# A change to a kernel

A Trainium2 kernel in raw Bass. Each change is traced through the code before it is run; then its result is given, and at the end why.

## The inputs

From the reference program:

~~~python
D_MODEL = 2048
BATCH = 1
SEQ = 256
DEPTH = 1
CHUNK = 64
MIX_WIDTH = D_MODEL
POOL_WIDTH = MIX_WIDTH // 2
POOL_WINDOWS = (2, 4, 8, 16)
POOL_GROUP = POOL_WIDTH // len(POOL_WINDOWS)
HGRN_WIDTH = MIX_WIDTH - POOL_WIDTH
HGRN_HEAD_DIM = 128
HGRN_HEADS = HGRN_WIDTH // HGRN_HEAD_DIM
IN_WIDTH = POOL_WIDTH + 4 * HGRN_WIDTH
D_FF = 4 * D_MODEL
EPS = 1e-6
GRID_W = 64
CTX_LEN = 256
N_MIXERS = 3
N_MOD = 6
NEG_INF = -1e30
D_FF_2 = 5632
FFN_CONV = 3
CHUNK_2 = 128
A_WIDTH = 2 * D_MODEL
A_GROUPS = 16
NA_HEADS = 16
NA_HEAD_DIM = D_MODEL // NA_HEADS
NA_KH_MAX = 8
NA_KW = 16
RNN_WIDTH = D_MODEL
RNN_HEADS = 16
RNN_HEAD_DIM = RNN_WIDTH // RNN_HEADS
RNN_CONV = 4
RG_C = 8.0
N_A_LAYERS = (DEPTH + N_MIXERS - 1) // N_MIXERS
N_B_LAYERS = (DEPTH + N_MIXERS - 2) // N_MIXERS
N_C_LAYERS = (DEPTH + N_MIXERS - 3) // N_MIXERS
_drawn_inputs = setup_inputs
def setup_inputs(seed=0):
    out = dict(first_inputs(seed))
    for name, value in second_inputs(seed + 1).items():
        if name != "x":
            out[name + "_2"] = value
    return out
def setup_inputs(seed=0):
    import zlib
    import numpy as np
    out = dict(_drawn_inputs(seed))
    spreads = {}
    factors = {'pool_b': 4.947,
     'ada_b_2': 2.673,
     'ffn_conv_b_2': 7.666,
     'a_g_v_2': 3.61,
     'a_b_s_2': 2.764}
    for name, (base, spread) in spreads.items():
        noise = np.random.default_rng([zlib.crc32(name.encode()), seed]).standard_normal(out[name].shape)
        drawn = base * np.exp(spread * noise) if base else spread * noise
        out[name] = jnp.asarray(drawn.astype(out[name].dtype))
    for name, factor in factors.items():
        out[name] = (out[name] * factor).astype(out[name].dtype)
    return out
~~~

## The kernel

This version passes the check below. Parts that the changes do not touch are left out, as marked.

~~~python
import concourse.bass as bass
from concourse import mybir
from contextlib import ExitStack
F32 = mybir.dt.float32
F32R = mybir.dt.float32r
I32 = mybir.dt.int32
ACT = mybir.ActivationFunctionType
ALU = mybir.AluOpType
AX = mybir.AxisListType
P = 128
T = 256
D = 2048
KT = D // P
NC = 512
MT = NC // P
UK = 2
UW = UK * NC
RING = 4
# ... lines 19 to 22 left out
HEADS = 8
HD = 128
POOLT = 8
WINDOWS = (2, 4, 8, 16)
PAD = 16
# ... lines 28 to 32 left out
G_MLP = 14
G_AV = G_MLP + 32
G_AU = G_AV + 8
G_FF = G_AU + 16
# ... lines 37 to 44 left out
H_A, H_F = 16, 24
S_X, S_MIX, S_X1, S_MLP, S_X2, S_ATT, S_END = range(7)
SQ_MIX, SQ_MLP = 4, 16
ROW_MIX, ROW_MLP, ROW_END, ROW_GATE, ROW_GATE2 = range(5)
def first_unit(j):
    return j * GU if j <= G_DT else G_DT * GU + (j - G_DT) * DTU
# ... lines 51 to 57 left out
def build(nc, xt, wstream, astream, cT, adab, gains, rows, gvrow, cwp, bsp, wsT, poolw, poolp, lbl, masks, corr,
          eye_in, out):
    ctx = ExitStack()
    with ctx:
        ctx.enter_context(nc.sbuf_tensor("slab", [P, SPAN // 4], F32))
# ... lines 63 to 69 left out
        def place(name, offset, shape, dt=F32):
            return nc.alloc_sbuf_tensor_at(name, shape, dt, offset=offset)
        sem = lambda n: ctx.enter_context(nc.semaphore(n))
        KB = 1024
        raw = place("raw", region(16 * KB), [P, RING, UW])
        whi = place("whi", region(16 * KB), [P, RING, UW], F32R)
        wlo = place("wlo", region(16 * KB), [P, RING, UW], F32R)
        xs = place("xs", region(32 * KB), [P, KT, 2 * T], F32R)
        o_hs = region(32 * KB)
        hs = place("hs", o_hs, [P, KT, 2 * T], F32R)
        x = place("x", region(16 * KB), [P, 2, D])
        o_v = region(32 * KB)
        o_out = region(16 * KB)
        o_ada = region(16 * KB)
# ... lines 84 to 89 stand in the diff
        wide = place("wide", o_vs, [P, 2 * NC])
        vs = place("vs", o_vs, [P, 2, NC])
        acc = place("acc", o_out, [P, 2, D])
        ws = place("ws", o_out, [P, 16, P])
# ... lines 94 to 103 left out
        fg = place("fg", o_v, [P, HEADS, T])
        sgt = place("sgt", o_v, [P, 2, HEADS * HD])
        qq = place("qq", o_v + 8 * KB, [P, HEADS, T])
        mixf = place("mixf", o_v + 8 * KB, [P, HEADS, T])
        vv = place("vv", o_v + 16 * KB, [P, 2, HEADS * HD])
# ... lines 109 to 115 left out
        PW = PAD + T
        uu = place("uu", o_out, [P, POOLT, PW])
# ... lines 118 to 127 left out
        gain = place("gain", region(4 * 64), [P, 4, KT])
        cw = place("cw", region(2 * FF2T * 4 * 4), [P, 2 * FF2T, 4])
        bs = place("bs", region(64), [P, 16])
        ab = place("ab", region(4 * 64), [P, 4, KT])
        mod = place("mod", region(4 * 64), [P, 4, KT])
        sc_c = place("sc_c", region(64), [P, KT])
        geff = place("geff", region(64), [P, KT])
        asum = place("asum", region(64), [P, KT])
        eye = place("eye", region(512), [P, P])
        ones = place("ones", region(512), [P, P])
# ... lines 138 to 142 left out
        ssq = place("ssq", region(7 * 32), [P, 7, 2, 4])
        var = place("var", region(64), [P, 7, 2])
        sd = place("sd", region(64), [P, 7, 2])
        rs = place("rs", region(64), [P, 7, 2])
# ... lines 147 to 153 left out
        cf = place("cf", o_vs + 3 * KB + 512, [P, KT])
        bank = [ctx.enter_context(nc.psum_tensor(f"bank{i}", [P, NC], F32)) for i in range(4)]
        mis = [ctx.enter_context(nc.psum_tensor(f"mis{i}", [P, NC], F32)) for i in range(4)]
# ... lines 157 to 162 stand in the diff
        gv_arrived = sem("gv_arrived")
        row_arrived = [sem(f"row_arrived{i}") for i in range(5)]
        out_sent = sem("out_sent")
        hi_ready = sem("hi_ready")
        lo_ready = sem("lo_ready")
        unit_used = sem("unit_used")
        bank_free = sem("bank_free")
# ... lines 170 to 189 left out
        var_ready = sem("var_ready")
        sd_ready = sem("sd_ready")
        rs_ready = sem("rs_ready")
# ... lines 193 to 198 stand in the diff
        mix_hi = sem("mix_hi")
        mix_lo = sem("mix_lo")
        h_sg = sem("h_sg")
# ... lines 202 to 222 left out
        ms_ready = sem("ms_ready")
# ... lines 224 to 238 left out
        def tiles(ap):
            return ap.rearrange("p (a t) -> p a t", a=2)
        def evac_at(j):
            return G_OUT * GU + 12 if j == G_OUT else first_unit(j) + units_of(j)
        block = ctx.enter_context(nc.Block())
        @block.sync
        def _(sp):
            def unit(n):
                if n >= RING:
                    sp.wait_ge(lo_ready, n - RING + 1)
                sp.dma_start(raw[:, n % RING, :], wstream[n:n + 1, :, :].rearrange("o p w -> p (o w)")
                             ).then_inc(raw_arrived[n % RING], 16)
            def ada(k):
                if k >= 2:
                    sp.wait_ge(ada_used, k - 1)
                sp.dma_start(aring[:, k % 2, :], astream[k:k + 1, :, :].rearrange("o p w -> p (o w)")
                             ).then_inc(ada_arrived[k % 2], 16)
            def row(r, dst):
                sp.dma_start(dst[:, :], rows[r:r + 1, :].to_broadcast([P, D])).then_inc(row_arrived[r], 16)
            def spatial_part(g):
# ... lines 259 to 272 stand in the diff
                unit(n)
                m = n - RING
                j, i = (m // GU, m % GU) if m < G_DT * GU else (G_DT, GU)
                if n == 78:
                    sp.wait_ge(h_sc, 18)
                    sp.wait_ge(p_d, 1)
                    row(ROW_MIX, gmix)
                if n == G_MLP * GU + RING:
                    sp.wait_ge(mix_lo, 8)
# ... lines 282 to 286 left out
                if n == (G_AV + 2) * GU:
                    sp.wait_ge(xs_lo, 24)
# ... lines 289 to 293 left out
                if G_AU <= j < G_FF and (j - G_AU) % 8 < 4 and i == 3 and g < 7:
                    sp.wait_ge(vs_ready, g + 1)
# ... lines 296 to 300 left out
            sp.wait_ge(out_act, 1)
            sp.dma_start(out[:, 0, 0:3 * NC], acc[:, 0, 0:3 * NC]).then_inc(out_sent, 16)
            sp.wait_ge(out_dve, 1)
            sp.dma_start(out[:, :, 3 * NC:], acc[:, :, 3 * NC:]).then_inc(out_sent, 16)
            sp.wait_ge(out_dve, 2)
            sp.dma_start(out[:, 1, 0:3 * NC], acc[:, 1, 0:3 * NC]).then_inc(out_sent, 16)
            sp.wait_ge(out_sent, 48)
        @block.tensor
        def _(pe):
            def feature_unit(kt0, n, first, last, pb):
                pe.wait_ge(lo_ready, n + 1)
                slot = n % RING
                for k in range(UK):
                    for m in range(MT):
# ... lines 315 to 321 left out
                        mm = pe.matmul(o, wlo[:, slot, c], h, start=False, stop=sp_, skip_group_check=True)
                mm.then_inc(unit_used, 1)
            def token_unit(src, kt0, n, first, last, pb):
                pe.wait_ge(lo_ready, n + 1)
                slot = n % RING
                for k in range(UK):
                    c = slice(k * NC, (k + 1) * NC)
                    for b in range(2):
# ... lines 330 to 334 left out
                        mm = pe.matmul(o, h, wlo[:, slot, c], start=False, stop=last and k == UK - 1)
                mm.then_inc(unit_used, 1)
            def group(j, src, token=True, wait=None, between=None):
                n, units = first_unit(j), units_of(j)
                if j >= 2:
                    pe.wait_ge(bank_free, 2 * j - 2)
                for u in range(units):
                    if wait:
                        pe.wait_ge(*wait(u))
                    if token:
                        token_unit(src, UK * u, n + u, u == 0, u == units - 1, 2 * (j % 2))
                    else:
                        feature_unit(UK * u, n + u, u == 0, u == units - 1, 2 * (j % 2))
# ... lines 348 to 360 stand in the diff
                        mm = pe.transpose(o, src, eye[:, :])
                mm.then_inc(xt_done, 1)
            def normed(z):
                def wait(u):
                    return xs_lo, 8 * z + u + 1
# ... lines 366 to 374 left out
            def hidden_to_features(hg, pair):
                pe.wait_ge(tok_ready, hg + 1)
                for m in range(MT):
                    for b in range(2):
                        mm = pe.transpose(mis[pair + m // 2][:, (m % 2) * T + b * P:(m % 2) * T + (b + 1) * P],
                                          t1[:, b, m * P:(m + 1) * P], eye[:, :])
                    if m % 2:
                        mm.then_inc(tr_done, 1)
            def ada_columns(c0):
                for c in range(c0, c0 + 8):
                    mm = pe.transpose(mis[c // MT][:, (c % MT) * P:(c % MT + 1) * P], aacc[:, c * P:(c + 1) * P],
                                      eye[:, :])
                mm.then_inc(ada_sum, 1)
            def ada_row(v):
                pe.wait_ge(ada_used, (v + 1) * ADA_PER_VEC)
                for c in range(4):
                    mm = pe.matmul(mis[c][:, :], ones[:, :], aacc[:, c * NC:(c + 1) * NC], start=True, stop=True)
                mm.then_inc(ada_sum, 2)
            def level(hf, l):
# ... lines 394 to 398 left out
                if LEVELS[l] == 128:
                    for h in range(4):
                        mm = pe.matmul(b[:, h * P:(h + 1) * P], kl[:, i, h * T:h * T + P],
                                       qe[:, i, h * P:(h + 1) * P], start=True, stop=True)
                else:
                    for s in range(8):
                        h, tt = s // 2, s % 2
                        mm = pe.matmul(b[:, s * 64:(s + 1) * 64],
                                       kl[:, i, h * T + tt * P:h * T + (tt + 1) * P],
                                       qe[:, i, s * 64:(s + 1) * 64], start=True, stop=True)
                mm.then_inc(h_sc, 1)
            def diagonal(hf):
# ... lines 411 to 413 left out
                for s in range(8):
                    h, tt = s // 2, s % 2
                    mm = pe.matmul(mis[2 + tt][:, h * P:(h + 1) * P], kk[:, h * T + tt * P:h * T + (tt + 1) * P],
                                   qq[:, 4 * hf + h, tt * P:(tt + 1) * P], start=True, stop=True)
                mm.then_inc(h_sc, 1)
            def weigh():
                pe.wait_ge(h_evac, half_level(1, len(LEVELS)) + 1)
                pe.wait_ge(bank_free, 12)
                for hh in range(HEADS):
# ... lines 423 to 427 left out
                    mm = pe.matmul(mis[2 + hf][:, c], sc[:, hf, 1, h, :], v[1], start=False, stop=True)
                mm.then_inc(h_o, 1)
            def pool():
                pe.wait_ge(p_d, 1)
                pe.wait_ge(h_oc, 1)
                for e in range(POOLT):
                    for k in range(2):
                        mm = pe.matmul(mis[e // 2][:, (e % 2) * T:(e % 2 + 1) * T],
                                       pw[:, 2 * (e // 2) + k, (e % 2) * P:(e % 2 + 1) * P],
                                       uu[:, 2 * (e // 2) + k, PAD:], start=k == 0, stop=k == 1)
                mm.then_inc(p_mm, 1)
            def heads_to_features(hf):
                pe.wait_ge(h_y, hf + 1)
                pe.wait_ge(mix_t, 4)
                for hh in range(4 * hf, 4 * hf + 4):
                    for b in range(2):
                        mm = pe.transpose(mis[hh // 2][:, (hh % 2) * T + b * P:(hh % 2) * T + (b + 1) * P],
# ... lines 445 to 452 stand in the diff
                work[(2 + (l + 5) // 8, (l + 5) % 8)] = (0, l)
                work[(4 + (l + 5) // 8, (l + 5) % 8)] = (1, l)
            for j in range(G_OUT):
# ... lines 456 to 461 stand in the diff
                    if (j, u) == (6, 1):
                        weigh()
                    if (j, u) == (8, 5):
# ... lines 465 to 467 left out
                group(j, xs, token=j in (4, 5, 8, 9), wait=normed(0), between=between)
            for i in range(2 * GU):
                g, u = i // (GU // 2) % 2, i % (GU // 2) + i // GU * (GU // 2)
                if u == 0:
                    pe.wait_ge(bank_free, 2 * (G_OUT + g) - 2)
# ... lines 473 to 480 left out
            for q in range(4):
                for p in range(4):
# ... lines 483 to 492 left out
                    group(j, xs, wait=normed(1), between=between)
# ... lines 494 to 513 left out
            def spatial(g):
# ... lines 515 to 517 left out
                for b in range(2):
                    for s in range(2):
                        mm = pe.matmul(mis[b][:, s * T:(s + 1) * T], ws[:, 2 * g + s, :], vs[:, b, s * T:(s + 1) * T],
# ... lines 521 to 546 left out
            for c in range(3):
                ups = 8 if c < 2 else 6
                for p in range(ups):
                    group(G_FF + 12 * c + p, xs, token=False, wait=normed(3),
# ... lines 551 to 554 left out
        def _(act):
# ... lines 556 to 563 left out
            def square_sum(dst, src, total):
                if squares[0]:
                    act.wait_ge(sq_step, squares[0])
                squares[0] += 1
                act.activation(dst, src, ACT.Square, accum_out=total).then_inc(sq_step, 1)
            def split(n):
                if n >= UNITS:
                    return
                slot = n % RING
                act.wait_ge(raw_arrived[slot], 16 * (n // RING + 1))
                if n >= RING:
                    act.wait_ge(unit_used, n - RING + 1)
                act.activation(whi[:, slot, :], raw[:, slot, :], ACT.Copy).then_inc(hi_ready, 1)
            def body(j, evac, after=None, done=0, last=True):
                units = units_of(j)
                for i in range(units):
                    if i == units - 1 and evac:
                        evac()
                    if i >= done and (last or i < units - 1):
                        split(first_unit(j) + RING + i)
                    if after:
                        after(i)
            def sqrt_table():
                act.activation(cell(), one[:, :], ACT.Sqrt)
            def sums_read(s):
                act.activation(cell(), one[:, :], ACT.Copy).then_inc(ss_ready, 1)
            def root(s):
                act.wait_ge(var_ready, s + 1)
                act.activation(sd[:, s, :], var[:, s, :], ACT.Sqrt, bias=eps[:, :], scale=1.0 / D
                               ).then_inc(sd_ready, 1)
            def feature_tmp(z, i):
                act.wait_ge(xt_done, 8 * z + i + 1)
                if i >= 2:
# ... lines 597 to 617 stand in the diff
                    if first:
                        first(i)
                    if 2 <= i < 2 + RING:
                        split(first_unit(j) + RING + i - 2)
            def hidden_hi(hg, tile, pair):
                for m in range(2):
# ... lines 624 to 633 stand in the diff
                    act.wait_ge(h_ff, 1)
                act.activation(sgf[:, :], fg[:, 4 * hf:4 * hf + 4, :], ACT.Sigmoid).then_inc(h_sg, 1)
            def logs(hf):
# ... lines 637 to 643 left out
            def bounds():
                act.activation(sc_c[:, :], cf[:, :], ACT.Sigmoid).then_inc(silu_e, 1)
# ... lines 646 to 652 left out
            def head_roots(hf):
                act.wait_ge(h_ss, hf + 1)
                h4 = slice(4 * hf, 4 * hf + 4)
                act.activation(hv[:, :, h4], hv[:, :, h4], ACT.Sqrt, bias=eps[:, :], scale=1.0 / HD).then_inc(h_sd, 1)
            def mix_pool():
                for i in range(4):
                    act.wait_ge(mix_t, i + 1)
                    act.activation(hs[:, 2 * i:2 * i + 2, 0:T], mixf[:, 2 * i:2 * i + 2, :], ACT.Copy
                                   ).then_inc(mix_hi, 1)
            def mix_heads(i):
                act.wait_ge(h_tr, i + 1)
                for k in range(2):
                    hh = 2 * i + k
                    ins = act.activation(hs[:, 8 + hh, 0:T], mis[i][:, k * T:(k + 1) * T], ACT.Copy,
                                         scale=pp[:, 2, hh:hh + 1])
# ... lines 668 to 691 stand in the diff
                        if l == 0:
                            prep(hf)
                        if l == 1:
                            logs(hf)
                        if 2 <= l <= len(LEVELS) + 1:
                            exps(hf, l - 2)
                    if (j, i) == (6, 3):
                        act.wait_ge(h_o, 1)
                        for c in range(4):
                            ins = act.activation(oo[:, c // 2, (c % 2) * NC:(c % 2 + 1) * NC], mis[c][:, :], ACT.Copy)
                        ins.then_inc(h_oc, 1)
                    if (j, i) == (8, 7):
                        mix_pool()
                    if (j, i) == (9, 1):
                        head_squares(0)
                    if (j, i) == (9, 2):
                        head_roots(0)
                    if (j, i) == (9, 7):
                        mix_heads(0)
                        mix_heads(1)
# ... lines 712 to 726 stand in the diff
                for b in range(2):
                    square_sum(t0[:, b, :], bank[2 * (j % 2) + b][:, :], ssq[:, S_MIX, b, g:g + 1])
                if g == 3:
                    sums_read(S_MIX)
            for g in range(4):
                def after(i, g=g):
                    i += g * GU
                    if i == 0:
                        head_squares(1)
                    if i == 1:
                        head_roots(1)
                    if i == 5:
                        mix_heads(2)
                        mix_heads(3)
                    if i == 11:
                        mix_squares(0)
# ... lines 743 to 749 stand in the diff
            def relu2(j, hg):
                act.wait_ge(unit_used, evac_at(j))
                if hg:
                    act.wait_ge(tr_done, 2 * hg)
                for b in range(2):
                    act.activation(t0[:, b, :], bank[2 * (j % 2) + b][:, :], ACT.Relu, scale=rs[:, S_X1, b:b + 1]
                                   ).then_inc(bank_free, 1)
                for b in range(2):
                    act.wait_ge(bank_free, 2 * j + b + 1)
                    ins = act.activation(t1[:, b, :], t0[:, b, :], ACT.Square)
# ... lines 760 to 766 left out
            for q in range(4):
                for p in range(4):
                    j, hg = G_MLP + 8 * q + p, 4 * q + p
                    def after(i, j=j, p=p, hg=hg):
                        if j == G_MLP and i in (4, 5):
                            x_squares(S_X1, i - 4)
                            if i == 5:
                                sums_read(S_X1)
                        if j == G_MLP and i == 6:
                            root(S_X1)
                            act.wait_ge(rs_ready, S_X1 + 1)
                        if i == 3 and p:
                            hidden_hi(hg - 1, 4 * (p - 1), 2 * ((hg - 1) % 2))
                    body(j, lambda: relu2(j, hg), after=after, done=RING if j == G_MLP else 0)
                for g in range(4):
                    def after(i, q=q, g=g):
                        if i == 3 and g == 0:
                            hidden_hi(4 * q + 3, 12, 2)
                        if q == 3 and g == 3 and i == 5:
                            sqrt_table()
# ... lines 787 to 797 left out
            def gelu_v(j, g):
                act.wait_ge(unit_used, evac_at(j))
                for b in range(2):
                    dst = vtok[:, b, g * NC:(g + 1) * NC]
# ... lines 802 to 822 left out
            for half in range(2):
                for p in range(4):
                    g = 4 * half + p
                    body(G_AU + 8 * half + p, lambda: gelu_u(G_AU + 8 * half + p, g),
                         after=lambda i: hidden_hi(H_A + g - 1, 4 * (p - 1), 2) if i == 3 and p else None)
                for g in range(4):
                    def after(i, g=g):
                        if i == 3 and g == 0:
                            hidden_hi(H_A + 4 * half + 3, 12, 2)
                        if half and g == 3 and i == 5:
                            sqrt_table()
                    body(G_AU + 8 * half + 4 + g, (lambda g=g: gated_squares(S_ATT, g, 0)) if half else None,
                         after=after, last=not (half and g == 3))
# ... lines 836 to 871 left out
                    def after(i, g=g):
                        if c == 2 and g == 3 and i == 2:
                            sqrt_table()
# ... lines 875 to 905 left out
        def _(dve):
# ... lines 907 to 911 left out
            def split(n):
                if n >= UNITS:
                    return
                slot = n % RING
                dve.wait_ge(hi_ready, n + 1)
                dve.tensor_tensor(wlo[:, slot, :], raw[:, slot, :], whi[:, slot, :].bitcast(F32), ALU.subtract
                                  ).then_inc(lo_ready, 1)
            def ada(k):
# ... lines 920 to 926 left out
                dve.scalar_tensor_tensor(out=a, in0=aring[:, k % 2, :], scalar=sc_c[:, kt:kt + 1], in1=a,
                                         op0=ALU.mult, op1=ALU.add).then_inc(ada_used, 1)
            def body(j, evac, after=None, done=0, last=True):
                units = units_of(j)
                for i in range(units):
                    if i == units - 1 and evac:
                        evac()
                    if i >= done and (last or i < units - 1):
                        split(first_unit(j) + RING + i)
                    if (k := ada_tile(j, i)) is not None:
                        ada(k)
                    if after:
                        after(i)
            def ada_take(v):
# ... lines 941 to 945 left out
                dve.tensor_tensor(mod[:, v, :], asum[:, :], ab[:, v, :], ALU.add).then_inc(ada_read, 1)
# ... lines 947 to 953 left out
            def variance(s, w):
                dve.wait_ge(ss_ready, s + 1)
                dve.tensor_reduce(var[:, s, :], ssq[:, s, :, 0:w], AX.X, ALU.add).then_inc(var_ready, 1)
            def inverse(s):
                dve.wait_ge(sd_ready, s + 1)
                dve.reciprocal(rs[:, s, :], sd[:, s, :]).then_inc(rs_ready, 1)
                dve.wait_ge(rs_ready, s + 1)
            def normalised(z, s, i):
                if i >= 3:
                    dve.wait_ge(xt_done, 8 * z + i - 2)
                for b in range(2):
                    ins = dve.tensor_scalar(xn[:, i % 3, b, :], x[:, b, i * T:(i + 1) * T], rs[:, s, b:b + 1], None,
                                            ALU.mult)
                ins.then_inc(xn_ready, 1)
            def normed_sum(s, c, w):
                for b in range(2):
                    o = x[:, b, c:c + w]
                    ins = dve.scalar_tensor_tensor(out=o, in0=acc[:, b, c:c + w], scalar=rs[:, s, b:b + 1], in1=o,
                                                   op0=ALU.mult, op1=ALU.add)
                return ins
            def features_lo(z, i):
# ... lines 975 to 987 stand in the diff
                        split(first_unit(j) + RING + i - 2)
            def hidden_lo(hg, tile, pair):
                for m in range(2):
                    dve.wait_ge(hid_hi, 2 * hg + m + 1)
                    c = slice(tile + 2 * m, tile + 2 * m + 2)
                    dve.tensor_tensor(hs[:, c, T:2 * T], tiles(mis[pair + m][:, :]), hs[:, c, 0:T].bitcast(F32),
                                      ALU.subtract).then_inc(hid_lo, 1)
            def prep(hf):
# ... lines 996 to 998 left out
                link(dve.tensor_scalar(kk[:, :], sgf[:, :], -1.0, 1.0, ALU.mult, ALU.add))
# ... lines 1000 to 1015 left out
            def operands(hf, l):
# ... lines 1017 to 1023 left out
                dve.tensor_tensor(qe[:, i % 2, :].rearrange("p (n m) -> p n m", m=m), halves(qh, m)[:, :, 1, :], e[:, 1],
                                  ALU.mult).then_inc(h_ops, 1)
# ... lines 1026 to 1082 left out
            def gate_heads(hf):
                c = slice(hf * NC, (hf + 1) * NC)
                dve.wait_ge(bank_free, 2 * (8 + hf) + 2)
                dve.wait_ge(h_oc, 1)
                dve.tensor_tensor(oo[:, :, c], oo[:, :, c], sgt[:, :, c], ALU.mult).then_inc(h_og, 1)
# ... lines 1088 to 1109 left out
            def bounds():
                dve.wait_ge(mix_arrived, 16 * 5)
                link(dve.tensor_tensor(lbm[:, :], lb2[:, 0, :], lb2[:, 1, :], ALU.max))
                link(dve.tensor_tensor(lb2[:, 0, :], lb2[:, 0, :], lbm[:, :], ALU.subtract))
                dve.tensor_tensor(lb2[:, 1, :], lb2[:, 1, :], lbm[:, :], ALU.subtract).then_inc(lb_s, 1)
                dve.wait_ge(silu_e, 1)
                link(dve.tensor_tensor(sc_c[:, :], sc_c[:, :], cf[:, :], ALU.mult))
# ... lines 1117 to 1119 left out
                link(dve.tensor_tensor(lbt[:, :], lb2[:, 0, :], lbm[:, :], ALU.mult))
                link(dve.tensor_scalar(oml[:, :], lbt[:, :], -1.0, 1.0, ALU.mult, ALU.add))
            dve.memset(ones[:, :], 1.0)
            dve.memset(eps[:, :], EPS)
            dve.memset(one[:, :], 1.0).then_inc(cst, 1)
# ... lines 1125 to 1136 stand in the diff
                        l = (j - j0) * 8 + i
                        if l == 0:
                            prep(hf)
                        if l == 1:
                            sums(hf)
                        if 2 <= l <= len(LEVELS) + 1:
# ... lines 1143 to 1148 stand in the diff
                        dve.wait_ge(h_sc, 18)
                        dve.memset(uu[:, :, 0:PAD], 0.0)
                        link(dve.memset(sa[:, :, 0:PAD], 0.0))
                        dve.memset(sb_[:, :, 0:PAD], 0.0).then_inc(ms_ready, 1)
                    if (j, i) in ((8, 0), (8, 1), (8, 2)):
                        pooled(i)
                    if (j, i) == (8, 7):
                        pool_out()
                    if (j, i) == (9, 0):
                        pool_lo()
                        gate_heads(0)
                    if (j, i) == (9, 1):
                        head_sums(0)
                    if (j, i) == (9, 2):
                        norm_heads(0)
# ... lines 1164 to 1170 stand in the diff
                    dve.wait_ge(sq_step, SQ_MIX + 2 * g + b + 1)
                    dve.tensor_tensor(acc[:, b, g * NC:(g + 1) * NC], bank[2 * (j % 2) + b][:, :],
                                      gmix[:, g * NC:(g + 1) * NC], ALU.mult).then_inc(bank_free, 1)
            for g in range(4):
                def after(i, g=g):
                    i += g * GU
                    if i == 0:
                        gate_heads(1)
                        head_sums(1)
                    if i == 1:
                        norm_heads(1)
                    if i == 5:
                        heads_lo(2)
                        heads_lo(3)
                    if i == 11:
                        dve.wait_ge(row_arrived[ROW_MIX], 16)
                        take_mix(0)
                body(G_OUT + g, (lambda g=g: take_mix(g)) if g else None, after=after, last=g < 3)
            variance(S_MIX, 4)
# ... lines 1190 to 1196 stand in the diff
                dve.wait_ge(unit_used, evac_at(j))
                for b in range(2):
                    o = acc[:, b, g * NC:(g + 1) * NC]
                    if q:
                        ins = dve.tensor_tensor(o, bank[2 * (j % 2) + b][:, :], o, ALU.add)
                    else:
                        ins = dve.tensor_copy(o, bank[2 * (j % 2) + b][:, :])
                    ins.then_inc(bank_free, 1)
            def take_mlp(j, g):
                dve.wait_ge(unit_used, evac_at(j))
                for b in range(2):
                    o = acc[:, b, g * NC:(g + 1) * NC]
                    dve.tensor_tensor(o, bank[2 * (j % 2) + b][:, :], o, ALU.add).then_inc(y_ready, 1)
                for b in range(2):
                    o = acc[:, b, g * NC:(g + 1) * NC]
                    dve.wait_ge(sq_step, SQ_MLP + 2 * g + b + 1)
                    dve.tensor_tensor(o, o, gmlp[:, g * NC:(g + 1) * NC], ALU.mult).then_inc(bank_free, 1)
            for q in range(4):
                for p in range(4):
                    j, hg = G_MLP + 8 * q + p, 4 * q + p
                    def after(i, j=j, p=p, hg=hg):
                        if j == G_MLP and i == 5:
                            variance(S_X1, 2)
                        if j == G_MLP and i == 6:
                            inverse(S_X1)
                        if i == 3 and p:
                            hidden_lo(hg - 1, 4 * (p - 1), 2 * ((hg - 1) % 2))
                    body(j, None, after=after, done=RING if j == G_MLP else 0)
                for g in range(4):
                    j = G_MLP + 8 * q + 4 + g
                    def after(i, q=q, g=g):
                        if i == 3 and g == 0:
                            hidden_lo(4 * q + 3, 12, 2)
                        if g == 3 and i == 5:
                            ada_take(q)
                            if q == 3:
                                dve.wait_ge(ada_read, 4)
                                dve.wait_ge(row_arrived[ROW_MLP], 16)
                                dve.scalar_tensor_tensor(out=geff[:, :], in0=mod[:, 1, :], scalar=1.0, in1=gain[:, 2, :],
                                                         op0=ALU.add, op1=ALU.mult)
# ... lines 1237 to 1240 left out
            dve.wait_ge(bank_free, 2 * G_AV)
# ... lines 1242 to 1249 left out
            features(2, lambda i: normalised(2, S_X2, i), G_AV,
                     first=lambda i: split(first_unit(G_AV) + RING - 1) if i == 0 else None)
# ... lines 1252 to 1290 left out
                    def after(i, p=p, g=g):
                        if i == 0:
                            scaled_v(g)
                        if i == 1 and not g:
                            gate_take(4, gate2, ROW_GATE)
                        if i == 3 and p:
                            hidden_lo(H_A + g - 1, 4 * (p - 1), 2)
# ... lines 1298 to 1300 left out
                    def after(i, g=g):
                        if i == 3 and g == 0:
                            hidden_lo(H_A + 4 * half + 3, 12, 2)
                        if half == 0 and g == 3 and i == 7:
                            gate_take(5, gate5, ROW_GATE2)
# ... lines 1306 to 1354 left out
                    def after(i, g=g):
                        if c == 2 and g and i == 1:
                            dve.wait_ge(gx_ready, 8 + 2 * g)
                            for b in range(2):
                                k = slice((g - 1) * NC, g * NC)
                                dve.tensor_tensor(acc[:, b, k], x[:, b, k], gend[:, k], ALU.mult)
# ... lines 1361 to 1405 left out
    adab = get("ada_b_2")[0].reshape(6, D)
    def cols(v):
        return v.reshape(-1, P).T
    gains = np.stack([cols(get("norm_mix_pre")[0]), cols(get("norm_mlp_pre")[0]), cols(get("norm_g_2")[0, 0]),
                      cols(get("norm_g_2")[0, 1])], axis=1)
    rows = np.stack([get("norm_mix_post")[0], get("norm_mlp_post")[0], get("final_g_2"), adab[2], adab[5]])
    cw = np.stack([cols(get("ffn_conv_w_2")[0, i]) for i in range(3)] + [cols(get("ffn_conv_b_2")[0])], axis=2)
# ... lines 1413 to 1445 left out
        args.append(nc.dram_tensor(name, a.shape, mybir.dt.from_np(a.dtype), kind="ExternalInput").ap())
# ... lines 1447 to 1450 left out
~~~

## The check

Each version is built for the chip and then run in the instruction-level simulator with its race detector on. The run must end, and the outputs must be finite and agree with the reference within bounds. A version can fail by a data race, a semaphore race, a deadlock, NaN or inf, wrong values, a read of memory that it has not written, or a refusal by the build. The simulator fills memory that was never written with NaN and refuses most reads of bytes that still belong to an earlier tile.

## Change 1, to the kernel above

~~~diff
--- before.py
+++ after.py
@@ -84,6 +84,8 @@
         o_vs = region(4 * KB)
         o_t = region(10 * KB)
         xn = place("xn", o_t, [P, 3, 2, T])
+        rsw = place("rsw", o_t, [P, 2, P])
+        rsb = place("rsb", o_t + KB, [P, T])
         t0 = place("t0", o_t + 2 * KB, [P, 2, NC])
         t1 = place("t1", o_t + 6 * KB, [P, 2, NC])
         gvb = place("gvb", o_t, [P, NC])
@@ -157,6 +159,7 @@
         raw_arrived = [sem(f"raw_arrived{i}") for i in range(RING)]
         ada_arrived = [sem(f"ada_arrived{i}") for i in range(2)]
         x_arrived = [sem(f"x_arrived{i}") for i in range(4)]
+        first_arrived = sem("first_arrived")
         par_arrived = sem("par_arrived")
         mix_arrived = sem("mix_arrived")
         ws_arrived = sem("ws_arrived")
@@ -193,6 +196,9 @@
         xn_ready = sem("xn_ready")
         xt_done = sem("xt_done")
         tm_ready = sem("tm_ready")
+        rsw_ready = sem("rsw_ready")
+        rsb_made = sem("rsb_made")
+        rsb_ready = sem("rsb_ready")
         xs_hi = sem("xs_hi")
         xs_lo = sem("xs_lo")
         mix_t = sem("mix_t")
@@ -259,14 +265,20 @@
                 sp.dma_start(ws[:, 2 * g:2 * g + 2, :], wsT[:, 2 * g:2 * g + 2, :]).then_inc(ws_arrived, 16)
             def gv_part(g):
                 sp.dma_start(gvb[:, :], gvrow[0:1, g * NC:(g + 1) * NC].to_broadcast([P, NC])).then_inc(gv_arrived, 16)
-            for i in range(4):
-                b, h = i % 2, i // 2
-                sp.dma_start(x[:, b, h * 1024:(h + 1) * 1024], xt[:, b, h * 1024:(h + 1) * 1024]
-                             ).then_inc(x_arrived[i], 16)
-            for dst, src in ((gain, gains), (cf, cT), (eye, eye_in), (cw, cwp), (ab, adab), (bs, bsp)):
+            def x_half(h):
+                for b in range(2):
+                    sp.dma_start(x[:, b, h * 1024:(h + 1) * 1024], xt[:, b, h * 1024:(h + 1) * 1024]
+                                 ).then_inc(x_arrived[2 * h + b], 16)
+            for dst, src in ((eye, eye_in), (gain, gains)):
+                sp.dma_start(dst[:], src).then_inc(first_arrived, 16)
+            x_half(0)
+            unit(0)
+            unit(1)
+            x_half(1)
+            for n in range(2, RING):
+                unit(n)
+            for dst, src in ((cf, cT), (cw, cwp), (ab, adab), (bs, bsp)):
                 sp.dma_start(dst[:], src).then_inc(par_arrived, 16)
-            for n in range(RING):
-                unit(n)
             for dst, src in ((pw, poolw), (pp, poolp), (lb2, lbl), (mk, masks), (cor, corr)):
                 sp.dma_start(dst[:], src).then_inc(mix_arrived, 16)
             for n in range(RING, UNITS):
@@ -348,13 +360,19 @@
                     if between:
                         between(u)
             def to_features(z, i):
-                pe.wait_ge(xn_ready, 8 * z + i + 1)
-                if i >= 4:
-                    pe.wait_ge(tm_ready, 8 * z + i - 3)
+                if z == 0:
+                    for b in range(2):
+                        pe.wait_ge(x_arrived[2 * (i // 4) + b], 16)
+                else:
+                    pe.wait_ge(xn_ready, 8 * (z - 1) + i + 1)
+                if i >= 4 and z < 2:
+                    pe.wait_ge(xs_lo, 8 * z + i - 3)
+                elif i >= 4:
+                    pe.wait_ge(tm_ready, 8 * (z - 2) + i - 3)
                 for k in range(2):
                     for b in range(2):
                         o = mis[i % 4][:, k * T + b * P:k * T + (b + 1) * P]
-                        if z == 1:
+                        if z < 2:
                             src = x[:, b, (2 * i + k) * P:(2 * i + k + 1) * P]
                         else:
                             src = xn[:, i % 3, b, k * P:(k + 1) * P]
@@ -445,8 +463,13 @@
                                           oo[:, b, hh * P:(hh + 1) * P], eye[:, :])
                     if hh % 2:
                         mm.then_inc(h_tr, 1)
+            def rs_row():
+                pe.wait_ge(rsw_ready, 1)
+                for b in range(2):
+                    mm = pe.matmul(mis[3][:, b * P:(b + 1) * P], rsw[:, b, :], eye[:, :], start=True, stop=True)
+                mm.then_inc(rsb_made, 1)
             pe.wait_ge(cst, 1)
-            pe.wait_ge(par_arrived, 16 * 6)
+            pe.wait_ge(first_arrived, 32)
             enter(0)
             work = {}
             for l in range(9):
@@ -456,6 +479,8 @@
                 def between(u, j=j):
                     if j == 0:
                         entering(0)(u)
+                        if u == 7:
+                            rs_row()
                     if (j, u) in work:
                         hf, l = work[(j, u)]
                         level(hf, l) if l < len(LEVELS) else diagonal(hf)
@@ -597,21 +622,26 @@
                     act.wait_ge(xs_lo, 8 * z + i - 1)
                 for k in range(2):
                     t = 2 * i + k
-                    src, dst = mis[i % 4][:, k * T:(k + 1) * T], t1[:, i % 2, k * T:(k + 1) * T]
-                    if z == 0:
-                        ins = act.activation(dst, src, ACT.Copy, scale=gain[:, 0, t:t + 1])
-                    elif z == 1:
-                        ins = act.activation(dst, src, ACT.Copy, scale=gain[:, 1, t:t + 1])
-                    else:
-                        ins = act.activation(dst, src, ACT.Identity, scale=geff[:, t:t + 1],
-                                             bias=mod[:, 2 * (z - 2), t:t + 1])
+                    ins = act.activation(t1[:, i % 2, k * T:(k + 1) * T], mis[i % 4][:, k * T:(k + 1) * T], ACT.Identity,
+                                         scale=geff[:, t:t + 1], bias=mod[:, 2 * (z - 2), t:t + 1])
                 ins.then_inc(tm_ready, 1)
+            def scaled_features(z, j, after):
+                for i in range(8):
+                    act.wait_ge(xt_done, 8 * z + i + 1)
+                    for k in range(2):
+                        t = 2 * i + k
+                        ins = act.activation(xs[:, t, 0:T], mis[i % 4][:, k * T:(k + 1) * T], ACT.Copy,
+                                             scale=gain[:, z, t:t + 1])
+                    ins.then_inc(xs_hi, 1)
+                    after(i)
+                    if 2 <= i < 2 + RING:
+                        split(first_unit(j) + RING + i - 2)
             def features(z, j, first=None):
                 feature_tmp(z, 0)
                 for i in range(8):
                     if 0 < i < 7:
                         feature_tmp(z, i + 1)
-                    act.wait_ge(tm_ready, 8 * z + i + 1)
+                    act.wait_ge(tm_ready, 8 * (z - 2) + i + 1)
                     act.activation(xs[:, 2 * i:2 * i + 2, 0:T], tiles(t1[:, i % 2, :]), ACT.Copy).then_inc(xs_hi, 1)
                     if i == 0:
                         feature_tmp(z, 1)
@@ -624,10 +654,6 @@
                     act.wait_ge(tr_done, 2 * hg + m + 1)
                     act.activation(hs[:, tile + 2 * m:tile + 2 * m + 2, 0:T], tiles(mis[pair + m][:, :]), ACT.Copy
                                    ).then_inc(hid_hi, 1)
-            def copy_out(dst, j):
-                act.wait_ge(unit_used, evac_at(j))
-                for b in range(2):
-                    act.activation(dst(b), bank[2 * (j % 2) + b][:, :], ACT.Copy).then_inc(bank_free, 1)
             def prep(hf):
                 act.wait_ge(bank_free, 4 * hf + 4)
                 if hf:
@@ -668,24 +694,29 @@
                 ins.then_inc(mix_hi, 1)
             act.wait_ge(cst, 1)
             sqrt_table()
-            for i in range(4):
-                act.wait_ge(x_arrived[i], 16)
-                b, h = i % 2, i // 2
-                square_sum(t0[:, :, :].rearrange("p b c -> p (b c)"), x[:, b, h * 1024:(h + 1) * 1024],
-                           ssq[:, S_X, b, h:h + 1])
-            sums_read(S_X)
+            def first_pass(i):
+                if i < 3:
+                    split(1 + i)
+                else:
+                    q = i - 3
+                    if q < 4:
+                        act.wait_ge(x_arrived[q], 16)
+                        b, h = q % 2, q // 2
+                        square_sum(t0[:, :, :].rearrange("p b c -> p (b c)"), x[:, b, h * 1024:(h + 1) * 1024],
+                                   ssq[:, S_X, b, h:h + 1])
+                    if q == 3:
+                        sums_read(S_X)
+            act.wait_ge(first_arrived, 32)
             split(0)
-            root(S_X)
-            split(1)
-            act.wait_ge(par_arrived, 16 * 6)
-            features(0, 0, first=lambda i: split(2 + i) if i < 2 else None)
-            dsts = [lambda b: fg[:, 2 * b:2 * b + 2, :], lambda b: qq[:, 2 * b:2 * b + 2, :],
-                    lambda b: fg[:, 4 + 2 * b:6 + 2 * b, :], lambda b: qq[:, 4 + 2 * b:6 + 2 * b, :],
-                    lambda b: vv[:, b, 0:NC], lambda b: vv[:, b, NC:2 * NC],
-                    lambda b: uu[:, 2 * b:2 * b + 2, PAD:], lambda b: uu[:, 4 + 2 * b:6 + 2 * b, PAD:]]
+            scaled_features(0, 0, first_pass)
             for j in range(G_OUT):
                 def after(i, j=j):
+                    if (j, i) == (0, 4):
+                        root(S_X)
                     if (j, i) == (1, 0):
+                        act.wait_ge(par_arrived, 16 * 4)
+                        act.wait_ge(rsb_made, 1)
+                        act.activation(rsb[:, :], mis[3][:, 0:T], ACT.Copy).then_inc(rsb_ready, 1)
                         bounds()
                     for hf, j0 in ((0, 2), (1, 4)):
                         l = (j - j0) * 8 + i
@@ -712,15 +743,16 @@
                 def evac(j=j):
                     if j >= 8:
                         act.wait_ge(h_ff, 2)
-                        act.wait_ge(unit_used, evac_at(j))
-                        for b in range(2):
-                            act.activation(sgt[:, b, (j - 8) * NC:(j - 7) * NC], bank[2 * (j % 2) + b][:, :],
-                                           ACT.Sigmoid).then_inc(bank_free, 1)
-                        return
-                    if j == 6:
-                        act.wait_ge(ms_ready, 1)
-                    copy_out(dsts[j], j)
-                body(j, evac, after=after, done=RING if j == 0 else 0)
+                        dst, kind = sgt[:, :, (j - 8) * NC:(j - 7) * NC], ACT.Sigmoid
+                    else:
+                        dst, kind = vv[:, :, (j - 4) * NC:(j - 3) * NC], ACT.Copy
+                    act.wait_ge(rs_ready, S_X + 1)
+                    act.wait_ge(bank_free, 2 * j)
+                    act.wait_ge(unit_used, evac_at(j))
+                    for b in range(2):
+                        act.activation(dst[:, b, :], bank[2 * (j % 2) + b][:, :], kind, scale=rs[:, S_X, b:b + 1]
+                                       ).then_inc(bank_free, 1)
+                body(j, evac if j in (4, 5, 8, 9) else None, after=after, done=RING if j == 0 else 0)
             def mix_squares(g):
                 j = G_OUT + g
                 act.wait_ge(unit_used, evac_at(j))
@@ -743,7 +775,7 @@
                 body(G_OUT + g, (lambda g=g: mix_squares(g)) if g else None, after=after, last=g < 3)
             root(S_MIX)
             split(first_unit(G_MLP) + RING - 1)
-            features(1, G_MLP)
+            scaled_features(1, G_MLP, lambda i: None)
             def x_squares(s, h):
                 for b in range(2):
                     square_sum(wide[:, :], x[:, b, h * 1024:(h + 1) * 1024], ssq[:, s, b, h:h + 1])
@@ -975,13 +1007,23 @@
                 dve.wait_ge(xs_hi, 8 * z + i + 1)
                 dve.tensor_tensor(xs[:, 2 * i:2 * i + 2, T:2 * T], tiles(t1[:, i % 2, :]),
                                   xs[:, 2 * i:2 * i + 2, 0:T].bitcast(F32), ALU.subtract).then_inc(xs_lo, 1)
-            def features(z, piece, j, first=None):
+            def scaled_lo(z, i):
+                dve.wait_ge(xs_hi, 8 * z + i + 1)
+                for k in range(2):
+                    t = 2 * i + k
+                    ins = dve.scalar_tensor_tensor(out=xs[:, t, T:2 * T], in0=mis[i % 4][:, k * T:(k + 1) * T],
+                                                   scalar=gain[:, z, t:t + 1], in1=xs[:, t, 0:T].bitcast(F32),
+                                                   op0=ALU.mult, op1=ALU.subtract)
+                ins.then_inc(xs_lo, 1)
+            def features(z, piece, j, first=None, then=None):
                 for i in range(3):
                     piece(i)
                 for i in range(8):
                     if first:
                         first(i)
-                    features_lo(z, i)
+                    (scaled_lo if z < 2 else features_lo)(z, i)
+                    if then:
+                        then(i)
                     if i + 3 < 8:
                         piece(i + 3)
                     if 2 <= i < 2 + RING:
@@ -1125,12 +1167,19 @@
             dve.memset(kl[:, :, :], 0.0)
             dve.memset(ones128[:, :], 1.0)
             link(dve.memset(sc[:, :, :, :, :], 0.0))
-            variance(S_X, 2)
+            dve.wait_ge(first_arrived, 32)
             split(0)
-            for i in range(4):
-                dve.wait_ge(x_arrived[i], 16)
-            inverse(S_X)
-            features(0, lambda i: normalised(0, S_X, i), 0, first=lambda i: split(1 + i) if i < 3 else None)
+            features(0, lambda i: None, 0, then=lambda i: split(1 + i) if i < 3 else None)
+            dsts = {0: lambda b: fg[:, 2 * b:2 * b + 2, :], 1: lambda b: qq[:, 2 * b:2 * b + 2, :],
+                    2: lambda b: fg[:, 4 + 2 * b:6 + 2 * b, :], 3: lambda b: qq[:, 4 + 2 * b:6 + 2 * b, :],
+                    6: lambda b: uu[:, 2 * b:2 * b + 2, PAD:], 7: lambda b: uu[:, 4 + 2 * b:6 + 2 * b, PAD:]}
+            def scaled_out(j):
+                dve.wait_ge(rsb_ready, 1)
+                dve.wait_ge(bank_free, 2 * j)
+                dve.wait_ge(unit_used, evac_at(j))
+                f = rsb[:, :].rearrange("p (o t) -> p o t", o=1).to_broadcast([P, 2, T])
+                for b in range(2):
+                    dve.tensor_tensor(dsts[j](b), tiles(bank[2 * (j % 2) + b][:, :]), f, ALU.mult).then_inc(bank_free, 1)
             for j in range(G_OUT):
                 def after(i, j=j):
                     for hf, j0 in ((0, 2), (1, 4)):
@@ -1143,6 +1192,15 @@
                             operands(hf, l - 2)
                         if 4 <= l <= len(LEVELS) + 4:
                             keep(hf, l - 4)
+                    if (j, i) == (0, 3):
+                        variance(S_X, 2)
+                    if (j, i) == (0, 5):
+                        inverse(S_X)
+                        for b in range(2):
+                            ins = dve.tensor_scalar(rsw[:, b, :], ones[:, :], rs[:, S_X, b:b + 1], None, ALU.mult)
+                        ins.then_inc(rsw_ready, 1)
+                    if j < 4 and i == 7:
+                        scaled_out(j)
                     if (j, i) == (1, 0):
                         bounds()
                     if (j, i) == (6, 0):
@@ -1164,7 +1222,7 @@
                     if (j, i) == (9, 7):
                         heads_lo(0)
                         heads_lo(1)
-                body(j, None, after=after, done=RING if j == 0 else 0)
+                body(j, (lambda j=j: scaled_out(j)) if j in (6, 7) else None, after=after, done=RING if j == 0 else 0)
             def take_mix(g):
                 j = G_OUT + g
                 for b in range(2):
@@ -1190,7 +1248,9 @@
             inverse(S_MIX)
             dve.wait_ge(bank_free, 2 * G_MLP)
             def joined(i):
-                if i % 2 == 0:
+                if i < 2:
+                    normed_sum(S_MIX, i * T, T).then_inc(xn_ready, 1)
+                elif i % 2 == 0:
                     normed_sum(S_MIX, i * T, NC).then_inc(xn_ready, 2)
             features(1, joined, G_MLP, first=lambda i: split(first_unit(G_MLP) + RING - 1) if i == 0 else None)
             def add_up(j, q, g):
~~~

### Trace

1. Hunks in order.
 - `rsw` at `o_t` and `rsb` at `o_t + KB`, 1 KiB each.
 - Semaphores `first_arrived`, `rsw_ready`, `rsb_made`, `rsb_ready`.
 - SP start: eye and gain on `first_arrived`, then x halves between units 0..3, and `par_arrived` now counts four DMAs.
 - PE `to_features`: z=0 reads `x` directly. `xn_ready` is rebased by 8 and `tm_ready` by 16, and z<2 reuses `mis` on `xs_lo`.
 - PE `rs_row` into `mis[3]`, called at (0,7).
 - ACT: `scaled_features` replaces the t1 path for z<2, `copy_out` goes, square sums move into the pass, `root` moves to (0,4), the `rsb` copy is at (1,0), and evacuation remains for j=4,5,8,9 only.
 - DVE: `scaled_lo`, `scaled_out` for j=0..3,6,7, variance at (0,3), inverse and `rsw` at (0,5), and `joined` split into steps of 1,1,2,2,2.

2. Bytes at `o_t`. `rsw` is 2·128·4 = 1024 bytes, [0,1K). `rsb` is 256·4 = 1024 bytes, [1K,2K). `t0` starts at 2K and `t1` at 6K, so the square sums into `t0` miss both. `xn` and `gvb` overlap them. z=0 no longer writes `xn`, z=1 never used it, and both z=2 and `gvb` come long after j=7. Other placements on lines 94 to 103, 109 to 115 and 118 to 127 are left out. `rsb` must survive until (7,7), and the printed lines show no writer there.

3. DMA counts. `first_arrived` gets 2·16 = 32, and PE, ACT and DVE each wait for 32 before using eye or gain. `par_arrived` reaches 64, and ACT waits `16 * 4` at (1,0) before `bounds()` reads `cf`. DVE reads `cf` after `silu_e`, which follows that wait. The printed waits for 96 are both removed. SP issues x halves and units 0..3 with no wait, so nothing blocks there.

4. z=0 pipeline and deadlock. PE `to_features(0,0)` waits `x_arrived[0]` and `[1]`; i=4 waits `[2]` and `[3]`, matching `x_arrived[2 * h + b]`. ACT: split(0), i=0 gives `xs_hi` 1, split(1); i=1, split(2); i=2, split(3), then split(4), which needs `unit_used` 1. Unit 0 needs `lo_ready` 1 and `xs_lo` 1, both available from DVE by then. In general ACT blocks after iteration i on unit i-2, while PE needs only `xs_lo` i+1 and hi/lo split i for unit i. At i=5 split(7) needs `unit_used` 4, meaning unit 3, whose `xs_lo` 4 comes from iteration 3. No cycle. The bodies of `enter` and `entering` are left out, but any order that puts feature i before unit i and feature 7 after unit 0 satisfies this.

5. Can PE overwrite a `mis` bank that DVE still reads? `to_features(0,4)` waits `xs_lo` 1. That increment follows DVE's second read of `mis[0]`, itself after ACT's `xs_hi` 1. For i=7, `xs_lo` 4 protects `mis[3]`. z=1 uses 8+i-3, after eight earlier increments. ACT's and DVE's reads of one bank are separated by `xs_hi`, so no collision is possible.

6. `scaled_lo` operands: one PSUM tensor, one SBUF tensor, a [P,1] scalar and an SBUF output. That respects the Trainium skill's PSUM page, which allows a VectorE instruction only one PSUM tensor input. The hi part is Copy with scale gain and the lo part is mis·gain minus hi: the same split without the row factor.

7. Row factor at j=0. ACT (features i=3..6) does four squares, then `ss_ready` 1. DVE (0,3) variance; ACT (0,4) split(8) needs unit 4, then `root`; DVE (0,5) inverse waits `sd_ready`, then waits `rs_ready` before reading `rs`. `ones` was completed before the linked memset. `rsw_ready` 1 releases PE after unit 7. That unit waited `xs_lo` 8, so both readers of `mis[3]` have finished. The product is out[m,n] = sum over k of rsw[k,b,m]·eye[k,n] = rs of token n on every partition. Both halves use start, and clearing bits leaves the first half's data intact. The shape is [P,256] and correct.

8. Does `scaled_out(0)` deadlock at (0,7)? It waits `rsb_ready`. ACT at (1,0) first does split(12): raw 12 needs `lo_ready` 9, which DVE gave at (0,4), and `unit_used` 9 needs unit 8. Group 1 has no `bank_free` wait, and `lo_ready` is already 12 from split(11). ACT then copies `mis[3]`. DVE reaches bounds afterwards, so ACT's silu_e/lb exchange can complete. No cycle.

9. `bank_free`. DVE: j=0..3 give 2,4,6,8. ACT waits 8, gives 9,10; waits 10, gives 11,12. DVE waits 12 and gives up to 16; ACT waits 16 and gives up to 20. The handovers are ordered, so increments of different engines cannot meet one wait. `gate_heads(1)` waits 20 before DVE's `take_mix` increments. PE group 2 waits 2, group 3 waits 4, group 4 waits 6 (DVE at (2,7)), and group 8 waits 14.

10. `keep` before `scaled_out`. At (2,7), keep(0,3) may need PE's level 3 at (3,0), unit 24. That needs `bank_free` 4, given at (1,7), and `lo_ready` 25, given at (2,4). At (4,7) the counterpart needs group 5's `bank_free` 8, given at (3,7). ACT's `prep(0)` waits 4 and `prep(1)` waits 8, both given earlier. The circular wait does not form.

11. Layouts. Groups 0..3, 6 and 7 are feature-major, so the token factor runs along the free axis, and `f` [P,2,T] matches `tiles(bank)`. Groups 4,5,8,9 are token-major, so `rs[:, S_X, b:b+1]` is right, also inside Sigmoid. DVE writes `uu` at (6,7) after its own `ms_ready` memsets, after `h_sc` 18 and after `unit_used` 56, which follows `weigh` at (6,1). The interior and the pads are disjoint. Is `uu`, now written by DVE, read by `pooled` without a wait? `pooled`'s lines are left out; ACT used to write `uu`, with `bank_free` as the printed signal, and DVE still increments it.

12. qq is now same-engine data for DVE, and fg passes from DVE to ACT. ACT's `prep` waits `bank_free` 4 and yields `h_sg`, and the `prep` and `operands` wait lines are partly left out. `kk` comes from `sgf`, so a completion wait through ACT is the natural link.

13. z=1: `joined` makes `xn_ready` 1,2,4,6,8. `to_features(1,2)` needs 3 and gets 4, and NC = 2T covers i=2,3. i=4 needs 5, supplied by joined(4) in DVE iteration 1. i=6 needs 7, supplied by joined(6) in iteration 3. For z=2, `tm_ready` starts from 0 under 8·(z-2), consistently for PE and ACT. DVE's `features_lo` waits only on `xs_hi`. `normalised` still uses 8z on `xt_done`, which still gets eight per z.

14. `mis[3]` after `rs_row`: the next printed PE level is at (2,5), depending on ACT's work after (1,0), so the `rsb` copy precedes it. `SQ_MIX` = 4 still matches four S_X squares.

15. No fault was found in the printed lines. The riskiest new access is the long-lived `rsb` at `o_t + KB`; against `t0` it is closed by the 2 KiB offset, while hidden overlays remain a residual risk. The row-factor handshake, the next risk, closes by `pe.wait_ge(rsw_ready, 1)`, `rsb_made` and `rsb_ready`. A pass is expected.

Verdict before the run: it passes the check (chance of passing: 77 in 100).

### Result

The version passed the check. It also gave the right result on a Trainium2 chip.

## Why change 1 passed

A near version failed with a data race:

~~~text
RaceCondition: Single-core race (core 0)
WRITE(raw_49) without proper synchronization with prior op READ(raw_49) which is DVE instruction #17, but this WRITE is only synchronized with DVE instructions through #16. The current op is SDMA packets on HWDGE queue of SP (qSPDynamicHW) engines 0,1,2,3,4,5,6,7,8,9,10,11,12,13,14,15 (#22 on engine 0).
Prior Instruction I-20836 : DVE TensorTensor wait:S[hi_ready]>=4 out=[dt.float32r@wlo_51_set+3072:[[4096, 128], [1, 1024]]] in=[dt.float32@raw_49_set+3072:[[4096, 128], [1, 1024]], dt.float32@whi_50_set+3072:[[4096, 128], [1, 1024]]] op=AluOpType.subtract  update:S[lo_ready]++1
[cut]
~~~

From that version to this one:

~~~diff
--- before.py
+++ after.py
@@ -1016,5 +1016,5 @@
                                                    op0=ALU.mult, op1=ALU.subtract)
                 ins.then_inc(xs_lo, 1)
-            def features(z, piece, j, first=None):
+            def features(z, piece, j, first=None, then=None):
                 for i in range(3):
                     piece(i)
@@ -1023,4 +1023,6 @@
                         first(i)
                     (scaled_lo if z < 2 else features_lo)(z, i)
+                    if then:
+                        then(i)
                     if i + 3 < 8:
                         piece(i + 3)
@@ -1168,5 +1170,5 @@
             dve.wait_ge(first_arrived, 32)
             split(0)
-            features(0, lambda i: None, 0, first=lambda i: split(i) if 0 < i < 4 else None)
+            features(0, lambda i: None, 0, then=lambda i: split(1 + i) if i < 3 else None)
             dsts = {0: lambda b: fg[:, 2 * b:2 * b + 2, :], 1: lambda b: qq[:, 2 * b:2 * b + 2, :],
                     2: lambda b: fg[:, 4 + 2 * b:6 + 2 * b, :], 3: lambda b: qq[:, 4 + 2 * b:6 + 2 * b, :],
~~~

The new start-up could most easily break in DVE's order of splits. `lo_ready` is one counter, and SP's `sp.wait_ge(lo_ready, n - RING + 1)` reads a count as "units up to n - RING are split". That rule comes from the code and holds only if DVE splits in unit order.

Inside `features`, iteration 2 ends with `split(first_unit(j) + RING + i - 2)`, which is split(4). With `then=lambda i: split(1 + i) if i < 3 else None`, DVE runs 0, then 1, 2 and 3 after the `scaled_lo` calls of iterations 0, 1 and 2, and only then 4. The kernel before the change had the same order through `first=lambda i: split(1 + i) if i < 3 else None`.

The near version used `split(i) if 0 < i < 4`, so DVE ran 0, 1, 2, 4, 3. The fourth increment came from split(4). SP's unit(7) waits for 4 and overwrites slot 3 while split(3) has yet to read it. The message names that pair: a DVE subtract with `hi_ready` >= 4 reading `raw` at offset 3072, which is 3·1024, against an SP write synchronized only through the preceding DVE instruction, #16 rather than #17.

The trace in hindsight. The forecast was right. Steps 4 and 5 carry the z=0 pipeline, and steps 7 to 9 carry the row factor and `bank_free`.

The gap is in step 4: it lists ACT's splits one by one but takes DVE's as "hi/lo split i for unit i", never placing split(3) against split(4). The near version broke exactly there.

Steps 2, 11 and 12 leaned on left-out lines: other placements, `pooled`'s lines, and the waits in `prep` and `operands`; step 12's "natural link" is a guess. The simulator pass settles those doubts for the checker, and the chip run gave the right result.

To carry over. When start-up work in a pipelined loop is moved between hooks, list every counted increment of each engine in order, including the loop's own later ones, and check that the n-th increment really belongs to unit n-1 before trusting a wait on the count.
